# A change to a kernel

A Trainium2 kernel in Tile. Each change is traced through the code before it is run; then its result is given, and at the end why.

## The inputs

From the reference program:

~~~python
D_MODEL = 1024
BATCH = 1
SEQ = 512
DEPTH = 1
M_HEADS = 4
M_HEAD_DIM = 256
M_WIDTH = M_HEADS * M_HEAD_DIM
M_CHUNK = 64
CONV_WIDTH = 4
N_HEADS = 8
N_KV_GROUPS = 2
N_HPG = N_HEADS // N_KV_GROUPS
N_HEAD_DIM = 64
N_WIDTH = N_HEADS * N_HEAD_DIM
N_KV_WIDTH = N_KV_GROUPS * N_HEAD_DIM
CMP_BLOCK = 32
CMP_STRIDE = 16
CMP_HIDDEN = 128
SEL_BLOCK = 64
SEL_TOPK = 16
WINDOW = 512
Q_BLOCK = 128
ROPE_THETA = 500000.0
ROPE_DIM = N_HEAD_DIM // 4
NORM_EPS = 1e-6
NEG = -1e30
FORCE = 1e9
IN_SPLITS = (
    ("m_q", M_WIDTH), ("m_k", M_WIDTH), ("m_v", M_WIDTH), ("m_o", M_WIDTH), ("m_z", M_WIDTH),
    ("m_i", M_HEADS), ("m_f", M_HEADS),
    ("n_q", N_WIDTH), ("n_kc", N_KV_WIDTH), ("n_vc", N_KV_WIDTH),
    ("n_ks", N_KV_WIDTH), ("n_vs", N_KV_WIDTH), ("n_kw", N_KV_WIDTH), ("n_vw", N_KV_WIDTH),
    ("n_g", 3 * N_HEADS), ("n_z", N_WIDTH),
    ("g_a", D_MODEL), ("g_b", D_MODEL),
)
IN_WIDTH = sum(w for _, w in IN_SPLITS)
~~~

The reference program's inputs, by name, type and shape:

~~~text
x: float32 [1, 512, 1024]
positions: int32 [1, 512]
norm_g: float32 [1, 1024]
w_in: float32 [1, 1024, 8992]
conv_q_w: float32 [1, 4, 1024]
conv_q_b: float32 [1, 1024]
conv_k_w: float32 [1, 4, 1024]
conv_k_b: float32 [1, 1024]
b_igate: float32 [1, 4]
b_fgate: float32 [1, 4]
mh_norm_g: float32 [1, 1024]
cmp_pos_k: float32 [1, 32, 64]
cmp_w1_k: float32 [1, 2048, 128]
cmp_w2_k: float32 [1, 128, 64]
cmp_pos_v: float32 [1, 32, 64]
cmp_w1_v: float32 [1, 2048, 128]
cmp_w2_v: float32 [1, 128, 64]
b_nsa_gate: float32 [1, 24]
w_branch_a: float32 [1, 1024, 1024]
w_branch_b: float32 [1, 512, 1024]
w_out: float32 [1, 1024, 1024]
final_norm_g: float32 [1024]
~~~

## The kernel

This version passes the check below. Parts that the changes do not touch are left out, as marked.

~~~python
from collections import deque
import numpy as np
import concourse.bacc as _bacc
import concourse.bass as bass
import concourse.tile as tile
from concourse import mybir
from concourse._compat import with_exitstack
from concourse.bass_utils import run_bass_kernel_spmd
F32 = mybir.dt.float32
F32R = mybir.dt.float32r
I32 = mybir.dt.int32
AF = mybir.ActivationFunctionType
OP = mybir.AluOpType
AX = mybir.AxisListType.X
T = 512
D = 1024
NT = T // 128
ND = D // 128
EPS = 1e-6
BIG = 1e30
NEGINF = -3.0e38
FILL = 3
START_FILL = 12
LAG = 3
NORM_FILL = 30
MQ, MK, MV, MO, MZ, MI = 0, 1024, 2048, 3072, 4096, 5120
NQ, NKC, NVC, NKS, NVS, NKW, NVW = 5128, 5640, 5768, 5896, 6024, 6152, 6280
NG, NZ, GA, GB = 6408, 6432, 6944, 7968
NCMP = 31
CI, CTRI, CROT, CCAUS, CDM, CCM, CC01, CINV, CEND = np.cumsum(
    [0, 128, 128, 128, 512, 128, 128, 128, 8]
).tolist()
def _constants():
    c = np.zeros((128, CEND), np.float32)
    p = np.arange(128)
    c[:, CI : CI + 128] = np.eye(128)
    c[:, CTRI : CTRI + 128] = p[:, None] <= p[None, :]
    for base in (0, 64):
        for i in range(8):
# ... lines 40 to 52 left out
def build(
    ctx, tc, x, positions, norm_g, w_in, conv_q_w, conv_q_b, conv_k_w, conv_k_b, b_igate,
    b_fgate, mh_norm_g, cmp_pos_k, cmp_w1_k, cmp_w2_k, cmp_pos_v, cmp_w1_v, cmp_w2_v,
    b_nsa_gate, w_branch_a, w_branch_b, w_out, final_norm_g, consts, out,
):
    nc = tc.nc
    ordered = {"act", "dve"}
    class Engine:
        def __init__(self, eng, name):
            self.eng, self.name = eng, name
        def __getattr__(self, op):
            fn = getattr(self.eng, op)
            def call(*args, **kw):
                ins = fn(*args, **kw)
                if self.name in ordered:
                    tc.keep_in_program_order(ins)
                return ins
            return call
    keep = tc.keep_in_program_order
    pe, pool = Engine(nc.tensor, "pe"), nc.gpsimd
    act, dve = Engine(nc.scalar, "act"), Engine(nc.vector, "dve")
    A = act.activation
    pers = ctx.enter_context(tc.tile_pool(name="pers", bufs=1))
    wp = ctx.enter_context(tc.tile_pool(name="wp", bufs=2))
    dram = ctx.enter_context(tc.tile_pool(name="dram", bufs=1, space=bass.MemoryType.DRAM))
    psum = ctx.enter_context(tc.tile_pool(name="psum", bufs=2, space=bass.MemoryType.PSUM))
    def bank(tag, bufs):
        return psum.tile([128, 512], F32, name=tag, tag=tag, bufs=bufs)
    PP = lambda: bank("pp", 3)
    PS = lambda: bank("ps", 2)
    PT = lambda: bank("pt", 2)
    PO = lambda: bank("po", 1)
    def f(ap):
        return ap.bitcast(F32)
    cpos = pers.tile([128, 32], F32, name="cpos")
    li = pers.tile([128, NT, 4], F32, name="li")
    lf = pers.tile([128, NT, 4], F32, name="lf")
    Fc = pers.tile([128, NT, 4], F32, name="Fc")
    rotR = pers.tile([128, 128], F32R, name="rotR")
    cst = pers.tile([128, CEND], F32, name="cst")
    ident = cst[:, CI : CI + 128]
    mhalf = pers.tile([128, 4], F32, name="mhalf")
    pool.memset(mhalf, -0.5)
    def rsqrt(pl, v, n, tag):
        r = pl.tile([128, n], F32, name=tag + "r", tag=tag + "r")
        t = pl.tile([128, n], F32, name=tag + "t", tag=tag + "t")
        pool.tensor_tensor(r, v, mhalf[:, :n], OP.pow)
        dve.tensor_tensor(t, v, r, OP.mult)
        dve.tensor_tensor(t, t, r, OP.mult)
        dve.tensor_scalar(t, t, -0.5, 1.5, OP.mult, OP.add)
        dve.tensor_tensor(r, r, t, OP.mult)
        return r
    def split(src, hi, lo, eng="a"):
        if eng == "a":
            A(hi, src, AF.Copy)
        elif eng == "p":
            pool.tensor_scalar(hi, src, 1.0, 1.0, OP.mult, OP.mult)
        else:
            dve.tensor_copy(hi, src)
        dve.tensor_tensor(lo, src, f(hi), OP.subtract)
    wv = w_in[0].rearrange("(k p) c -> p k c", p=128)
    def weights(src, eng="a"):
        nk, n = src.shape[1], src.shape[2]
        raw = wp.tile([128, nk, n], F32, name="wr", tag="wr", bufs=3)
        nc.sync.dma_start(raw, src)
        hi = wp.tile([128, nk, n], F32R, name="wh", tag="wh", bufs=4)
        lo = wp.tile([128, nk, n], F32R, name="wl", tag="wl", bufs=4)
        split(raw, hi, lo, eng)
        return hi, lo
    def wcols(c0):
        return weights(wv[:, :, c0 : c0 + 128])
    def wwide(view, c0):
        ws = [weights(view[:, k : k + 4, c0 : c0 + 256]) for k in (0, 4)]
        return (lambda k: ws[k // 4][0][:, k % 4, :]), (lambda k: ws[k // 4][1][:, k % 4, :])
    def mm3(ps, lh, ll, rh, rl, ks, start=True, stop=True):
        n = len(ks)
        for i, k in enumerate(ks):
            a, b, c, d = lh(k), ll(k), rh(k), rl(k)
            pe.matmul(ps, a, c, start=start and i == 0, stop=False)
            pe.matmul(ps, a, d, start=False, stop=False)
            pe.matmul(ps, b, c, start=False, stop=stop and i == n - 1)
    class Stream:
        def __init__(self, ahead):
            self.ahead, self.jobs, self.ready, self.cur = ahead, deque(), deque(), None
        def add(self, load, gen):
            self.jobs.append((load, gen))
        def fetch(self):
            while self.jobs and len(self.ready) < self.ahead:
                load, gen = self.jobs.popleft()
                self.ready.append((load(), gen))
        def step(self, n):
            while n:
                if self.cur is None:
                    self.fetch()
                    if not self.ready:
                        return
                    w, gen = self.ready.popleft()
                    self.cur = gen(w)
                    self.fetch()
                n -= 1
                if next(self.cur, self) is self:
                    self.cur = None
        def run(self, jobs=1):
            for _ in range(jobs):
                self.step(1)
                while self.cur is not None:
                    self.step(1)
        def drain(self):
            while self.cur is not None or self.jobs or self.ready:
                self.step(1)
    def passes(ps, lh, ll, rh, rl, nk):
        for k in range(nk):
            a, b, c, d = lh(k), ll(k), rh(k), rl(k)
            pe.matmul(ps, a, c, start=k == 0, stop=False)
            yield
            pe.matmul(ps, a, d, start=False, stop=False)
            yield
            pe.matmul(ps, b, c, start=False, stop=k == nk - 1)
            if k < nk - 1:
                yield
    def cols(c0, post, parts=1):
        def gen(w):
            ps = PP()
            n = T // parts
            for i in range(parts):
                ts = slice(i * n, i * n + n)
                yield from passes(
                    ps[:, ts], lambda k: w[0][:, k, :], lambda k: w[1][:, k, :],
                    lambda k: hTh[:, k, ts], lambda k: hTl[:, k, ts], ND,
                )
                if i < parts - 1:
                    yield
            post(ps)
# ... lines 186 to 188 left out
    def gate_ab(base, j):
        def post(ps):
            s = np0.tile([128, T], F32, name="sg", tag="sg", bufs=2)
            A(s, ps, AF.Tanh, scale=0.5)
            nc.sync.dma_start(gD[base, j], s)
        cols(base + j * 128, post)
    prm = pers.tile([128, 8, 11], F32, name="prm")
    gates = pers.tile([128, NT, 24], F32, name="gates")
    sel = pers.tile([128, 4], F32R, name="sel")
    cs = pers.tile([128, NT, 4], F32, name="cs")
    em = pers.tile([128, NT, 4], F32, name="em")
    lfs = pers.tile([128, NT, 4], F32, name="lfs")
    hTh = pers.tile([128, ND, T], F32R, name="hTh", tag="hTh")
    hTl = pers.tile([128, ND, T], F32R, name="hTl", tag="hTl")
    ghl = pers.tile([128, T], F32R, name="ghl")
    gate = pers.tile([128, NT, D], F32, name="gate", tag="gate")
    vD = dram.tile([128, NT, D], F32, name="vD")
    gD = {
        (b, j): dram.tile([128, T], F32, name=f"gD{b}_{j}") for b in (GA, GB) for j in range(ND)
    }
    nsa0 = tc.tile_pool(name="nsa0", bufs=1)
    np0 = nsa0.__enter__()
    vsw = np0.tile([128, NT, 2, 2, 2, 64], F32R, name="vsw")
    Ct = np0.tile([128, T], F32, name="Ct")
    St = np0.tile([128, T], F32, name="St")
    gp = np0.tile([128, NT, 32], F32, name="gp")
    tiny = np0.tile([128, 640], F32, name="tiny")
    posT = tiny[:, 256:260]
    wrp = tc.tile_pool(name="wrp", bufs=1, reuse_waits="tile")
    wr_ = wrp.__enter__()
    pairs = {(0, 0): "R0", (1, 0): "R1", (0, 1): "R2", (1, 1): "R3"}
    def quarter(view, i, j):
        qs = [wr_.tile([128, 2, 512], F32, name="R", tag=pairs[i, j], bufs=2) for _ in range(2)]
        for n, q in enumerate(qs):
            ks = slice(i * 4 + n * 2, i * 4 + n * 2 + 2)
            nc.sync.dma_start(q, view[:, ks, j * 512 : j * 512 + 512])
        return qs
    def next_matrix():
        pairs[0, 0], pairs[1, 0] = pairs[1, 0], pairs[0, 0]
    def quarters(view, order=((0, 0), (1, 0), (0, 1), (1, 1))):
        return {ij: quarter(view, *ij) for ij in order}
    vview = wv[:, :, MV : MV + D]
    def hilo(qs):
        out = []
        for q in qs:
            hi = wp.tile([128, 2, 512], F32R, name="wh", tag="wh", bufs=4)
            lo = wp.tile([128, 2, 512], F32R, name="wl", tag="wl", bufs=4)
            split(q, hi, lo)
            out.append((hi, lo))
        return out
    with tc.tile_pool(name="ph0", bufs=2, side="right") as p0, tc.tile_pool(
        name="small", bufs=1, side="right"
    ) as sp:
        SW = 288
        xts = [p0.tile([128, D], F32, name="xt", tag="xt", bufs=4) for _ in range(NT)]
        raw = sp.tile([128, ND, SW], F32, name="sraw")
        grow = p0.tile([128, D], F32, name="grow", bufs=1)
        keep(nc.scalar.dma_start(grow[96:97, :], norm_g))
        act.preload_act_table_set("natural_log_exp_and_others")
        ordered.add("pe")
        zero = p0.tile([128, 384], F32R, name="zero", bufs=1)
        dve.memset(f(zero), 0.0)
        dve.memset(grow[:96, :], 0.0)
        idle = PO()
        def warm(n):
            for _ in range(n):
                pe.matmul(idle[:, :256], zero[:, :128], zero[:, 128:], start=True, stop=True)
        warm(9)
        for hs in (slice(0, 512), slice(512, D)):
            nc.sync.dma_start(xts[0][:, hs], x[0, 0:128, hs])
        nc.sync.dma_start(cst[:, :CTRI], consts[:, :CTRI])
        nc.sync.dma_start(xts[1], x[0, 128:256, :])
        for k in (0, 4):
            ks = slice(k, k + 4)
            nc.sync.dma_start(raw[:, ks, 0:128], wv[:, ks, NVS : NVS + 128])
            nc.sync.dma_start(raw[:, ks, 128:280], wv[:, ks, NVW : NVW + 152])
            nc.sync.dma_start(raw[:, ks, 280:288], wv[:, ks, MI : MI + 8])
        for tb in range(2, NT):
            nc.sync.dma_start(xts[tb], x[0, tb * 128 : (tb + 1) * 128, :])
        one = p0.tile([128, 128], F32, name="one", bufs=1)
        pool.memset(one, 1.0)
        gB = []
        for hf in range(2):
            ps = PS()
            pe.matmul(ps, one[:97], grow[:97, hf * 512 : hf * 512 + 512], start=True, stop=True)
            gB.append(ps)
        warm(6)
        shi = sp.tile([128, ND, SW], F32R, name="shi")
        slo = sp.tile([128, ND, SW], F32R, name="slo")
        def small_hi(k, eng):
            ks = slice(k, k + 2)
            if eng == "a":
                A(shi[:, ks], raw[:, ks], AF.Copy)
            else:
                keep(pool.tensor_scalar(shi[:, ks], raw[:, ks], 1.0, 1.0, OP.mult, OP.mult))
        def small_lo(k):
            ks = slice(k, k + 2)
            dve.tensor_tensor(slo[:, ks], raw[:, ks], f(shi[:, ks]), OP.subtract)
        ssq = p0.tile([128, NT + 1], F32, name="ssq", bufs=1)
        rs = []
        def squares(tb):
            sq = p0.tile([128, D], F32, name="sq", tag="sq", bufs=1)
            for n in range(1 if tb else 2):
                hs = slice(0, D) if tb else slice(n * 512, n * 512 + 512)
                part = ssq[:, NT * n + tb : NT * n + tb + 1]
                A(sq[:, hs], xts[tb][:, hs], AF.Square, accum_out=part, scale=D**-0.5)
        def factor(tb):
            v = p0.tile([128, 1], F32, name="v", tag="v", bufs=4)
            r = p0.tile([128, 1], F32, name="r", tag="r", bufs=4)
            rs.append(r)
            keep(pool.tensor_scalar(v, ssq[:, tb : tb + 1], EPS, None, OP.add))
            if tb == 0:
                keep(pool.tensor_tensor(v, v, ssq[:, NT : NT + 1], OP.add))
            keep(pool.tensor_tensor(r, v, mhalf[:, 0:1], OP.pow))
        def stats(tb):
            squares(tb)
            factor(tb)
        bif = sp.tile([128, 8], F32, name="bif")
        bng = sp.tile([128, 24], F32, name="bng")
        for j in (0, 1):
            for base in (GA, GB):
                gate_ab(base, j)
        def evacuate(tb, ps):
            pv = ps[:, 0:256].rearrange("p (b g d) -> p b g d", b=2, g=2)
            for b in range(2):
                split(pv[:, b], vsw[:, tb, b, :, 0, :], vsw[:, tb, b, :, 1, :])
            dve.tensor_tensor(gp[:, tb, 0:24], ps[:, 256:280], bng, OP.add)
            dve.tensor_tensor(gp[:, tb, 24:32], ps[:, 280:288], bif, OP.add)
        stats(0)
        blk = [slice(tb * 128, tb * 128 + 128) for tb in range(NT)]
        banks = {}
        def normed(tb, hf):
            hs = slice(hf * 512, hf * 512 + 512)
            xv = xts[tb][:, hs]
            dve.scalar_tensor_tensor(xv, xv, rs[tb][:, 0:1], gB[hf], OP.mult, OP.mult)
        def turned(tb, hf, bank):
            for k in range(4):
                o = hf * 512 + k * 128
                pe.transpose(bank[:, k * 128 : (k + 1) * 128], xts[tb][:, o : o + 128], ident)
            banks[tb, hf] = bank.rearrange("p (k t) -> p k t", k=4)
        def high(tb, hf):
            A(hTh[:, hf * 4 : hf * 4 + 4, blk[tb]], banks[tb, hf], AF.Copy)
        def whole(tb, hf):
            q = gate[:, tb // 2 * 2 + hf].rearrange("p (k t) -> p k t", k=4)
            A(q[:, :, tb % 2 * 128 : tb % 2 * 128 + 128], banks[tb, hf], AF.Copy)
        def low(tb, hf):
            ks = slice(hf * 4, hf * 4 + 4)
            dve.tensor_tensor(
                hTl[:, ks, blk[tb]], banks[tb, hf], f(hTh[:, ks, blk[tb]]), OP.subtract
            )
        sums = {}
        def some_of(tb, kind, ks, stop=False):
            ks = list(ks)
            start = tb not in sums
            if start:
                sums[tb] = PP()
            for k in ks:
                l = (hTl if kind == "lh" else hTh)[:, k, blk[tb]]
                r = (slo if kind == "hl" else shi)[:, k, :]
                pe.matmul(
                    sums[tb][:, :SW], l, r, start=start and k == ks[0], stop=stop and k == ks[-1]
                )
        lo4, hi4 = range(4), range(4, 8)
        normed(0, 0)
        turned(0, 0, PT())
        warm(3)
        normed(0, 1)
        turned(0, 1, PT())
        stats(1)
        small_hi(0, "p")
        high(0, 0)
        high(0, 1)
        small_hi(2, "a")
        warm(4)
        low(0, 0)
        normed(1, 0)
        turned(1, 0, PP())
        some_of(0, "hh", lo4)
        normed(1, 1)
        turned(1, 1, idle)
        low(0, 1)
        small_hi(6, "p")
        high(1, 0)
        high(1, 1)
        small_hi(4, "a")
        small_lo(0)
        small_lo(2)
        low(1, 0)
        low(1, 1)
        some_of(0, "lh", lo4)
        some_of(1, "hh", lo4)
        some_of(0, "hh", hi4)
        some_of(0, "lh", hi4)
        some_of(1, "hh", hi4)
        some_of(0, "hl", lo4)
        some_of(1, "hl", lo4)
        some_of(1, "lh", lo4)
        some_of(1, "lh", hi4)
        whole(0, 0)
        whole(0, 1)
        stats(2)
        small_lo(6)
        small_lo(4)
        some_of(0, "hl", (6, 7, 4, 5), stop=True)
        some_of(1, "hl", (6, 7, 4, 5), stop=True)
        whole(1, 0)
        whole(1, 1)
        stats(3)
        nc.sync.dma_start(bif[:, 0:4], b_igate[0].partition_broadcast(128))
        nc.sync.dma_start(bif[:, 4:8], b_fgate[0].partition_broadcast(128))
        nc.sync.dma_start(bng, b_nsa_gate[0].partition_broadcast(128))
        for hf in range(2):
            normed(2, hf)
            turned(2, hf, PT())
        three = idle, PS()
        for hf in range(2):
            normed(3, hf)
            turned(3, hf, three[hf])
        vq = quarters(vview, ((0, 0), (1, 0)))
        for tb in (2, 3):
            for hf in range(2):
                high(tb, hf)
                low(tb, hf)
            if tb == 2:
                evacuate(0, sums[0])
        w1 = hilo(vq[0, 0])
        evacuate(1, sums[1])
        for tb in (3, 2):
            for hf in (1, 0):
                whole(tb, hf)
        for tb in (2, 3):
            some_of(tb, "hh", lo4)
            some_of(tb, "hl", lo4)
            some_of(tb, "hh", hi4)
            some_of(tb, "hl", hi4)
            some_of(tb, "lh", lo4)
            some_of(tb, "lh", hi4, stop=True)
        ordered.discard("pe")
        evacuate(2, sums[2])
        stream.fetch()
        vq.update(quarters(vview, ((0, 1), (1, 1))))
        evacuate(NT - 1, sums[3])
        sp.tile([128, 120], F32, name="pad")
    wino = tc.tile_pool(name="wino", bufs=1, reuse_waits="tile")
    wn = wino.__enter__()
    parts = {
        k: (wn.tile([128, 4, 256], F32R, name=k + "h"), wn.tile([128, 4, 256], F32R, name=k + "l"))
        for k in ("S2", "S3", "S1", "S4")
    }
    for i, k in enumerate(("A11", "A12", "A21", "A22")):
        r, c = slice(i // 2 * 256, i // 2 * 256 + 256), slice(i % 2 * 4, i % 2 * 4 + 4)
        parts[k] = hTh[:, c, r], hTl[:, c, r]
    def token_sums():
        a11, a12, a21, a22 = (gate[:, q].rearrange("p (k t) -> p k t", k=4) for q in range(4))
        t = dve.tensor_tensor
# ... lines 444 to 448 left out
        yield
        split(c, *parts["S2"])
        split(a, *parts["S3"])
        yield
        split(b, *parts["S1"])
        split(d, *parts["S4"])
    def plus(dst, a, b, held=lambda ins: ins):
        for d, x, y in zip(dst, a, b):
            held(dve.tensor_tensor(d, x, y, OP.add))
        return dst
    def product(banks, k, ws, start=True, tbs=(0, 1), cs=slice(0, 512)):
        ah, al = parts[k]
        for tb in tbs:
            ts = slice(tb * 128, tb * 128 + 128)
            for c in range(4):
                wh, wl = (w[:, c % 2, cs] for w in ws[c // 2])
                first, last = start and c == 0, c == 3
                m = lambda l, r, first=False, last=False: pe.matmul(
                    banks[tb][:, cs], l, r, start=first, stop=last, skip_group_check=True
                )
                m(ah[:, c, ts], wh, first)
                m(ah[:, c, ts], wl)
                m(al[:, c, ts], wh, False, last)
    WS = lambda: [wn.tile([128, 2, 512], F32, name="T", tag="T", bufs=4) for _ in range(2)]
    def winograd(qs, target, sink, between=(), w1=None):
        between = dict(between)
        def keep(banks, tag):
            out = []
            for tb, b in enumerate(banks):
                t = wn.tile([128, 512], F32, name=tag, tag=f"{tag}{tb}")
                A(t, b, AF.Copy)
                out.append(t)
            return out
        def finish(j, half, banks, kept, op):
            for i in range(2):
                tb = half * 2 + i
                t = target(j, tb)
                dve.tensor_tensor(t, banks[i], kept[i], op)
                sink(j, tb, t)
        def do(name):
            for fn in between.get(name, ()):
                fn()
        b11, b21, b12, b22 = qs[0, 0], qs[1, 0], qs[0, 1], qs[1, 1]
        X = [PS() for _ in range(2)]
        product(X, "A11", w1 or hilo(b11))
        do("P1")
        a = keep(X, "ka")
        Z = [PP() for _ in range(2)]
        w2 = hilo(b21)
# ... lines 498 to 508 left out
        do("P6")
        z = keep(X, "kz")
        w7 = hilo(t3)
        t4 = plus(t2, t2, b21)
        product(X, "S3", w7, False)
        do("P7")
        w = keep(X, "kw")
        w4 = hilo(t4)
        t1 = plus(WS(), b11, b12)
# ... lines 518 to 521 left out
        Y = [PT() for _ in range(2)]
# ... lines 523 to 527 left out
    def staged(j, tb):
        return wn.tile([128, 512], F32, name="cq", tag="cq", bufs=2)
    def part(j, tb):
        return gate[:, tb, j * 512 : j * 512 + 512]
    def v_out(j, tb, t):
        if t.space == bass.MemoryType.PSUM:
            c = staged(j, tb)
            A(c, t, AF.Copy)
            t = c
        nc.sync.dma_start(vD[:, tb, j * 512 : j * 512 + 512], t)
    def o_out(j, tb, t):
        A(part(j, tb), t, AF.Tanh, scale=0.5)
    zt = []
    def z_out(j, tb, t):
        if not zt:
            zt.append(wn.tile([128, D], F32, name="zt", tag="zt"))
        u = zt[0][:, tb % 2 * 512 : tb % 2 * 512 + 512]
        A(u, t, AF.Tanh, scale=0.5)
        dve.scalar_tensor_tensor(u, u, 1.0, t, OP.add, OP.mult)
        g = part(j, tb)
        dve.scalar_tensor_tensor(g, g, 1.0, u, OP.add, OP.mult)
    def params():
        nc.sync.dma_start(cst[:, CTRI:], consts[:, CTRI:])
        rows = wn.tile([128, D], F32, name="zt", tag="zt")[:11]
        crow = tiny[:32, 384:512]
        pi = tiny[:4, 512:640].bitcast(I32)
        nc.sync.dma_start(pi, positions[0].rearrange("(a b) -> a b", a=4))
        nc.sync.dma_start(crow[0:16, :], cmp_pos_k[0].rearrange("(a b) d -> a (b d)", b=2))
        nc.sync.dma_start(crow[16:32, :], cmp_pos_v[0].rearrange("(a b) d -> a (b d)", b=2))
        r0 = 0
        for a in (conv_q_w, conv_q_b, conv_k_w, conv_k_b, mh_norm_g):
            src = a[0] if len(a.shape) == 3 else a
            nc.sync.dma_start(rows[r0 : r0 + src.shape[0], :], src)
            r0 += src.shape[0]
        yield
        pool.tensor_scalar(rotR, cst[:, CROT : CROT + 128], 1.0, 1.0, OP.mult, OP.mult)
        ps = PP()
        for k in range(8):
# ... lines 566 to 574 left out
    def angles():
        ang = tiny[:, 0:64].rearrange("p (i b j) -> p i b j", i=2, b=NT)
        kk = tiny[:, 64:128].rearrange("p (i b j) -> p i b j", i=2, b=NT)
        sc = tiny[:, 128:192].rearrange("p (i b j) -> p i b j", i=2, b=NT)
        inv = cst[:, CINV : CINV + 8]
        for i in range(2):
            dve.tensor_tensor(
# ... lines 582 to 585 left out
        MAGIC = 12582912.0
# ... lines 587 to 596 left out
        pads = wn.tile([128, D], F32, name="zt", tag="zt")
# ... lines 598 to 602 left out
        for g in range(2):
            for o in (0, 8):
                dve.tensor_copy(cpad[:, :, g, o : o + 8], sc[:, 1])
                dve.tensor_copy(spad[:, :, g, o : o + 8], sc[:, 0])
        A(gates, gp[:, :, 0:24], AF.Tanh, scale=0.5)
        dve.tensor_scalar(gates, gates, 0.5, 0.5, OP.mult, OP.add)
        dve.tensor_copy(li, gp[:, :, 24:28])
        fa = tiny[:, 260:276].rearrange("p (b h) -> p b h", b=NT)
        fe = tiny[:, 276:292].rearrange("p (b h) -> p b h", b=NT)
        fz = tiny[:, 292:308].rearrange("p (b h) -> p b h", b=NT)
        fq = tiny[:, 308:324].rearrange("p (b h) -> p b h", b=NT)
        A(fa, gp[:, :, 28:32], AF.Abs)
        A(fe, fa, AF.Exp, scale=-1.0)
        dve.tensor_scalar(fz, fe, 2.0, None, OP.add)
# ... lines 617 to 623 left out
        dve.tensor_tensor(fz, fa, fz, OP.mult)
        dve.scalar_tensor_tensor(lf, gp[:, :, 28:32], 0.0, fz, OP.min, OP.subtract)
        yield
        for src, dst in ((cpad, Ct), (spad, St)):
# ... lines 628 to 632 left out
            A(dst, ps, AF.Copy)
    sums = token_sums()
    step = lambda: next(sums, None)
    job = stream.run
    more = params()
    load = lambda: next(more)
    turn = angles()
    winograd(vq, staged, v_out, {
        "P1": (step,), "t3": (job,), "t2": (job, load), "P2": (step,), "w6": (job, step, job),
        "P6": (ordered.clear,), "P7": (lambda: next(more, None),), "P4": (lambda: next(turn),), "P5": (lambda: next(turn, None),),
    }, w1)
    next_matrix()
    winograd(quarters(wv[:, :, MO : MO + D]), part, o_out)
    for base in (GA, GB):
        gate_ab(base, 2)
    next_matrix()
    winograd(quarters(wv[:, :, MZ : MZ + D]), staged, z_out, {"P6": (job,), "P4": (job,)})
    wino.__exit__(None, None, None)
    wrp.__exit__(None, None, None)
# ... lines 652 to 655 left out
    nsa = tc.tile_pool(name="nsa", bufs=1)
    np_ = nsa.__enter__()
    KC = [np_.tile([128, 2, 2, 32], F32R, name=f"KC{g}") for g in range(2)]
    VC = [np_.tile([128, 2, 2, 64], F32R, name=f"VC{g}") for g in range(2)]
    rp = tc.tile_pool(name="rope", bufs=2)
    rpp = rp.__enter__()
    yb_pool = tc.tile_pool(name="ybp", bufs=1, side="right")
    ybp = yb_pool.__enter__()
    ybh = ybp.tile([128, 4, T], F32R, name="ybh")
    ybl = ybp.tile([128, 4 * T + 264], F32R, name="ybl")[:, : 4 * T]
# ... lines 666 to 668 left out
    def silu2(dst, ps, pl, tag, bufs=2):
        t = pl.tile([128, T], F32, name="sl", tag=tag, bufs=bufs)
        A(t, ps, AF.Tanh, scale=0.5)
        dve.scalar_tensor_tensor(dst, t, 1.0, ps, OP.add, OP.mult)
    def rope_a(ps):
        h = rpp.tile([128, T], F32R, name="rh", tag="rh")
        l = rpp.tile([128, T], F32R, name="rl", tag="rl")
        split(ps, h, l)
        a = rpp.tile([128, T], F32, name="ra", tag="ra")
        dve.tensor_tensor(a, ps, Ct, OP.mult)
        return h, l, a
    def rope_b(h, l, a):
        pr = PP()
        pe.matmul(pr, rotR, h, start=True, stop=False)
        pe.matmul(pr, rotR, l, start=False, stop=True)
        b = rpp.tile([128, T], F32, name="rb", tag="rb", bufs=1)
        dve.tensor_tensor(b, pr, St, OP.mult)
        dve.tensor_tensor(a, a, b, OP.add)
        return a
    cmp_pool = tc.tile_pool(name="cmp", bufs=1, side="right")
    cp = cmp_pool.__enter__()
    Xs, W1, W2, roped = [], [], [], {}
    for i, (w1, w2) in enumerate(((cmp_w1_k, cmp_w2_k), (cmp_w1_v, cmp_w2_v))):
        W1.append(cp.tile([128, 16, 128], F32, name=f"w1t{i}"))
        W2.append(cp.tile([128, 2, 64], F32, name=f"w2t{i}"))
    def blocks(i):
        def post(ps):
            w1, w2 = ((cmp_w1_k, cmp_w2_k), (cmp_w1_v, cmp_w2_v))[i]
            nc.sync.dma_start(W1[i], w1[0].rearrange("(j q) h -> q j h", q=128))
            for g in range(2):
                nc.sync.dma_start(W2[i][:, g, :], w2[0])
            Z = cp.tile([128, 2, 256], F32, name=f"Z{i}")
            for g in range(2):
# ... lines 702 to 708 left out
            X = cp.tile([128, 16, 2, 32], F32, name=f"X{i}")
# ... lines 710 to 719 left out
    def hidden(i):
        ph = PS()
        for j in range(16):
            pe.matmul(
# ... lines 724 to 726 left out
        u = cp.tile([128, 64], F32, name=f"u{i}")
        u2 = cp.tile([128, 64], F32, name=f"u2{i}")
# ... lines 729 to 736 left out
    def compress_k(hd):
        pk = PS()
        pe.matmul(pk[:, 0:64], W2[0].rearrange("p g d -> p (g d)"), hd, start=True, stop=True)
        for g in range(2):
            for hh in range(2):
                s = slice(hh * 64, hh * 64 + 64)
                split(pk[s, g * 32 : g * 32 + 32], KC[g][s, 0, hh, :], KC[g][s, 1, hh, :])
    def compress_v(hd):
        pk = PS()
        pe.matmul(pk[:64, 0:64], hd, W2[1][:, 0, :], start=True, stop=True)
        for g in range(2):
            for hh in range(2):
                s = slice(hh * 32, hh * 32 + 32)
                split(pk[g * 32 : g * 32 + 32, 0:64], VC[g][s, hh, 0, :], VC[g][s, hh, 1, :])
            dve.tensor_copy(VC[g][64:128], f(VC[g][0:64]))
    KK = [[np_.tile([128, 2, T], F32R, name=f"k{g}{i}") for i in range(2)] for g in range(2)]
    def keys(b, k):
        for g in range(2):
            s = slice(g * 64, g * 64 + 64)
            o = slice((1 - g) * 64, (1 - g) * 64 + 64)
            kh, kl = KK[g][0][:, b], KK[g][1][:, b]
            A(kh[s, :], k[s, :], AF.Copy)
            dve.tensor_tensor(kl[s, :], k[s, :], f(kh[s, :]), OP.subtract)
            nc.sync.dma_start(f(kh[o, :]), f(kh[s, :]))
            nc.sync.dma_start(f(kl[o, :]), f(kl[s, :]))
    heads = {}
    def queries(c):
        def post(ps):
            roped["q", c] = rope_a(ps)
        cols(NQ + c * 128, post)
    def query_heads(c):
        H, L, a = roped.pop(("q", c))
        q = rope_b(H, L, a)
        Th = []
        for hh in range(2):
            s = slice(hh * 64, hh * 64 + 64)
            o = slice((1 - hh) * 64, (1 - hh) * 64 + 64)
            t = rpp.tile([128, T], F32R, name="Th", tag=f"Th{hh}")
            A(t[s, :], q[s, :], AF.Copy)
            dve.tensor_tensor(t[o, :], q[s, :], f(t[s, :]), OP.subtract)
            Th.append(t)
        heads[c] = H, L, Th
    def kpost(b):
        def post(ps):
            roped["k", b] = rope_a(ps)
        return post
    outs = {}
    def zpath(c):
        def post(ps):
            oc = outs.pop(c)
            nz = rpp.tile([128, T], F32, name="nz", tag="z", bufs=1)
            silu2(nz, ps, rpp, "slt", 1)
            dve.scalar_tensor_tensor(oc, oc, 0.5, nz, OP.mult, OP.mult)
            split(oc, ybh[:, c, :], ybl[:, c, :])
        cols(NZ + c * 128, post)
    queries(0)
    later = [(base, j) for j in range(3, ND) for base in (GA, GB)]
    def some(n):
        for base, j in later[:n]:
            gate_ab(base, j)
        del later[:n]
# ... lines 798 to 804 left out
    def mgate():
        pool.memset(f(ghl), 0.0)
        pool.memset(f(sel), 0.0)
        for o in (0, 32):
            keep(dve.tensor_copy(sel[o : o + 4, :], ident[0:4, 0:4]))
        ones = np_.tile([128, 128], F32, name="ones")
        pool.memset(ones, 1.0)
        dve.memset(lfs[:, 0], 0.0)
        for tb in range(1, NT):
# ... lines 814 to 816 left out
        fl = lambda t: t.rearrange("p b h -> p (b h)")
        pe.matmul(pg[:, 0:16], cst[:, CTRI : CTRI + 128], fl(lf), start=True, stop=False)
        pe.matmul(pg[:, 0:16], ones, fl(lfs), start=False, stop=True)
        dve.tensor_copy(Fc, pg[:, 0:16].rearrange("p (b h) -> p b h", b=NT))
        dve.tensor_tensor(cs, li, Fc, OP.subtract)
        yield
        pc = PP()
        for tb in range(NT):
            pe.transpose(pc[:4, tb * 128 : tb * 128 + 128], cs[:, tb], ident)
        gx = rpp.tile([4, T], F32, name="gx", tag="rb", bufs=1)
        cT = rpp.tile([4, T], F32, name="cT", tag="z", bufs=1)
        dve.tensor_copy(cT, pc[:4, :])
        dve.tensor_tensor_scan(gx, cT, cT, 0.0, OP.max, OP.max)
        split(gx, ghl[0:4, :], ghl[32:36, :], "d")
        for _ in range(4):
            yield
        pm = PP()
        for tb in range(NT):
# ... lines 835 to 852 left out
    ap_ = tc.tile_pool(name="att", bufs=2)
    at = ap_.__enter__()
    causal = cst[:, CCAUS : CCAUS + 512]
    POFF = [0, 128, 384, 768]
    KOFF = [0, 512, 896, 1152]
    gv = gates.rearrange("p b (h r) -> p b h r", r=3)
    cm = cst[:, CCM : CCM + 128].rearrange("p (b n) -> p b n", b=NT)
    c01 = cst[:, CC01 : CC01 + 128].rearrange("p (b n) -> p b n", b=NT)
    comp = {}
    def compressed(c):
        g = c // 2
        H, L, _ = heads[c]
        psc = PP()
        kcv = KC[g].rearrange("p i g n -> p (i g n)")
        for qb in range(NT):
            qs, o = slice(qb * 128, qb * 128 + 128), qb * 128
            pe.matmul(psc[:, o : o + 128], H[:, qs], kcv, start=True, stop=False)
            pe.matmul(psc[:, o : o + 64], L[:, qs], kcv[:, 0:64], start=False, stop=True)
        sc = at.tile([128, NT, 2, 32], F32, name="sc", tag="sc", bufs=1)
        mx = at.tile([128, 8, 8], F32, name="mx", tag="mx")[:, 0, :]
# ... lines 873 to 896 left out
        pc = at.tile([128, T], F32R, name="pc", tag="pc", bufs=1)
# ... lines 898 to 900 left out
    def softmax_block(c, hh, b, qb, pss, P, st):
        n = (qb + 1) * 128
        pv = P[:, POFF[qb] : POFF[qb] + n]
        dve.tensor_tensor_reduce(
            out=pv, in0=pss, in1=causal[:, 512 - n : 512], scale=-0.125,
            scalar=-NEGINF, op0=OP.add, op1=OP.min, accum_out=st[:, 0, qb : qb + 1],
        )
        A(pv, pv, AF.Exp, bias=st[:, 0, qb : qb + 1], scale=-1.0, accum_out=st[:, 1, qb : qb + 1])
    def score(c, hh, b, qb, pair):
        kh, kl = KK[c // 2]
        n = (qb + 1) * 128
        tq = heads[c][2][hh][:, qb * 128 : qb * 128 + 128]
        if qb == 0:
            if b == 0:
                pss = PS()
                pe.matmul(pss[:, :256], tq, kh[:, :, :128], start=True, stop=False)
                pe.matmul(pss[:, :256], tq, kl[:, :, :128], start=False, stop=True)
                for i in range(2):
                    softmax_block(c, hh, i, 0, pss[:, i * 128 : i * 128 + 128], *pair[i])
            return
        pss = PS()
        pe.matmul(pss[:, :n], tq, kh[:, b, :n], start=True, stop=False)
        pe.matmul(pss[:, :n], tq, kl[:, b, :n], start=False, stop=True)
        P, st = pair[b]
        softmax_block(c, hh, b, qb, pss[:, :n], P, st)
# ... lines 926 to 931 left out
    def ptrans(P, kb):
        n = 512 - kb * 128
        pt = PT()
        for qb in range(kb, NT):
            pe.transpose(
                pt[:, (qb - kb) * 128 : (qb - kb) * 128 + 128],
                P[:, POFF[qb] + kb * 128 : POFF[qb] + kb * 128 + 128], ident,
            )
        th = at.tile([128, 512], F32R, name="pth", tag="pth", bufs=3)
        tl = at.tile([128, 512], F32R, name="ptl", tag="ptl", bufs=3)
        split(pt[:, :n], th[:, :n], tl[:, :n])
        return th, tl
    def pvmul(c, b, kb, po, th, tl):
        n = 512 - kb * 128
        vl = vsw[:, kb, b, c // 2].rearrange("p h d -> p (h d)")
        pe.matmul(po[:, kb * 128 :], vl, th[:, :n], start=False, stop=False)
        pe.matmul(po[:, kb * 128 :], vl, tl[:, :n], start=False, stop=b == 1 and kb == 3)
    def collect(c, hh, po):
        s = slice(hh * 64, hh * 64 + 64)
        if hh == 0:
            outs[c] = at.tile([128, T], F32, name="oc", tag="oc")
        oc = outs[c]
        A(oc[s, :], po[64:128, :], AF.Copy)
        dve.tensor_tensor(oc[s, :], po[0:64, :], oc[s, :], OP.add)
        if hh == 1:
            zpath(c)
            stream.jobs.rotate(1)
    units = [(c, hh, b) for c in range(4) for hh in range(2) for b in range(2)]
    side = []
    def tick(n=FILL):
        stream.step(n)
        for gen in list(side):
            if next(gen, side) is side:
                side.remove(gen)
    def new_p():
        return (
            at.tile([128, 1280], F32, name="P", tag="P", bufs=3),
            at.tile([128, 8, NT], F32, name="st", tag="st", bufs=4),
        )
# ... lines 971 to 977 left out
    for i, (c, hh, b) in enumerate(units):
# ... lines 979 to 994 left out
        for kb in range(NT):
            tt = ptrans(cur[0], kb)
            tick()
            def apply(c=c, hh=hh, b=b, kb=kb, tt=tt):
                if b == 0 and kb == 0:
                    acc[0] = PO()
                    vc = VC[c // 2][:, hh].rearrange("p i d -> p (i d)")
                    pe.matmul(acc[0], vc, comp[c], start=True, stop=False)
                pvmul(c, b, kb, acc[0], *tt)
                if b == 1 and kb == 3:
                    collect(c, hh, acc[0])
# ... lines 1006 to 1018 left out
    yap = ctx.enter_context(tc.tile_pool(name="yap", bufs=1))
    yah = yap.tile([128, ND, T], F32R, name="yah", tag="yah")
    yal = yap.tile([128, ND, T], F32R, name="yal", tag="yal")
    sgp = ctx.enter_context(tc.tile_pool(name="sgp", bufs=3))
    mlp = tc.tile_pool(name="ml", bufs=1)
    mp = mlp.__enter__()
    later_only = cst[:, CDM : CDM + 128].unsqueeze(1).broadcast_to([128, NT, 128])
    qk, vv, ready = {}, {}, set()
    def conv(i, h, e):
        def post(ps):
            if e == 0:
                qk[i, h] = (
                    mp.tile([128, 2, T], F32R, name=f"qkh{i}", tag=f"qkh{i}"),
                    mp.tile([128, 2, T], F32R, name=f"qkl{i}", tag=f"qkl{i}"),
# ... lines 1033 to 1036 left out
            u = mp.tile([128, T], F32, name="u", tag="u", bufs=2)
            A(u, ps, AF.Identity, bias=w(4), scale=w(3))
            for s in (1, 2, 3):
                dve.scalar_tensor_tensor(u[:, s:], ps[:, : T - s], w(3 - s), u[:, s:], OP.mult, OP.add)
            th = mp.tile([128, T], F32, name="th", tag="th", bufs=1)
            A(th, u, AF.Tanh, scale=0.5)
            dve.scalar_tensor_tensor(u, th, 1.0, u, OP.add, OP.mult)
            split(u, hi[:, e], lo[:, e])
            ready.add((i, h, e))
        cols((MQ, MK)[i] + (h * 2 + e) * 128, post)
    def values(h):
        v = wp.tile([128, NT, 256], F32, name="wr", tag="wr", bufs=3)
        nc.sync.dma_start(v, vD[:, :, h * 256 : h * 256 + 256])
        vh = mp.tile([128, NT * 258 + 120], F32R, name="vh", tag="vh")[:, : NT * 258]
        vh = vh.rearrange("p (b d) -> p b d", b=NT)
        vl = mp.tile([128, NT, 256], F32R, name="vl", tag="vl")
        vv[h] = vh, vl
        pool.memset(f(vh[:, :, 256:257]), 1.0)
        pool.memset(f(vh[:, :, 257:258]), 0.0)
        split(v, vh[:, :, 0:256], vl)
    wav = w_branch_a[0].rearrange("(k p) c -> p k c", p=128)
    wbv = w_branch_b[0].rearrange("(k p) c -> p k c", p=128)
    wov = w_out[0].rearrange("(k p) c -> p k c", p=128)
    merged = []
    def branch(base, j, yh, yl, nk):
        def gen(w):
# ... lines 1063 to 1069 left out
            if base == GB:
                if not merged:
                    merged.append(pers.tile([128, ND, T], F32, name="mB", tag="hTh"))
                dve.scalar_tensor_tensor(merged[0][:, j], s, 1.0, ps, OP.add, OP.mult)
            else:
                keep(dve.scalar_tensor_tensor(s, s, 1.0, ps, OP.add, OP.mult))
                merge(j, s)
        def load():
            halves[base, j] = sgp.tile([128, T], F32, name="s", tag="s")
            nc.sync.dma_start(halves[base, j], gD[base, j])
            if nk == ND:
                return weights(wav[:, :, j * 128 : j * 128 + 128])
            if j % 2 == 0:
                halves["w"] = weights(wbv[:, :, j * 128 : j * 128 + 256])
            return halves["w"]
# ... lines 1085 to 1093 left out
    for h in range(4):
        (qh, ql), (kh, kl) = qk[0, h], qk[1, h]
        vh, vl = vv[h]
        pgb = PS()
        sl = sel[:, h : h + 1].broadcast_to([128, 128])
        pe.matmul(pgb, sl, ghl, start=True, stop=True)
        dg = mp.tile([128, T], F32, name="dg", tag="dg")
        dve.tensor_tensor(
# ... lines 1102 to 1104 left out
        Dm = mp.tile([128, 1280], F32, name="Dm", tag="Dm")
        for sb in range(NT):
            o, n = KOFF[sb], 512 - sb * 128
            bias = cs[:, sb, h : h + 1]
            A(Dm[:, o : o + 128], dg[:, sb * 128 : sb * 128 + 128], AF.Exp, bias=bias, scale=-1.0)
            if n > 128:
                A(Dm[:, o + 128 : o + n], pgb[:, (sb + 1) * 128 :], AF.Exp, bias=bias, scale=-1.0)
        Sh = mp.tile([128, 1280], F32R, name="Sh", tag="Sh")
        Sl = mp.tile([128, 1280], F32R, name="Sl", tag="Sl")
        for sb in range(NT):
            o, n = KOFF[sb], 512 - sb * 128
            pss = PS()
            ss = slice(sb * 128, sb * 128 + 128)
            mm3(
# ... lines 1119 to 1122 left out
            dve.scalar_tensor_tensor(dv, pss[:, :n], 0.015625, dv, OP.mult, OP.mult)
            split(dv, Sh[:, o : o + n], Sl[:, o : o + n])
            stream.step(6)
        num = mp.tile([128, NT, 258], F32, name="num", tag="num")
        bs = mp.tile([128, NT, 6], F32, name="bs", tag="bs")
        mv = mp.tile([128, NT, 2], F32, name="mv", tag="mv")
        for tb in range(NT):
            po = PO() if tb == 2 else PT()
            for sb in range(tb + 1):
                a = KOFF[sb] + (tb - sb) * 128
# ... lines 1133 to 1144 left out
        rho = mp.tile([128, NT], F32, name="rho", tag="rho")
        va = mp.tile([128, NT], F32, name="va", tag="va")
# ... lines 1147 to 1154 left out
        for tb in range(NT):
# ... lines 1156 to 1166 left out
        for e in range(2):
            pt = PT()
            for tb in range(NT):
                pe.transpose(
# ... lines 1171 to 1180 left out
    with tc.tile_pool(name="fin", bufs=1, reuse_waits="tile") as fp:
        meh = fp.tile([128, ND, T], F32R, name="meh")
        mel = fp.tile([128, ND, T], F32R, name="mel")
        Sh_ = pers.tile([128, 4, 4, 256], F32R, name="mSh", tag="hTl")
        Sl_ = pers.tile([128, 4, 4, 256], F32R, name="mSl", tag="gate")
# ... lines 1186 to 1190 left out
        def merged_sums(i):
            a, b = merged[0][:, i], merged[0][:, i + 4]
            a1, a2, b1, b2 = a[:, :256], a[:, 256:], b[:, :256], b[:, 256:]
            dve.tensor_tensor(b2, a2, b2, OP.subtract)
            dve.tensor_tensor(a2, a1, a2, OP.subtract)
            dve.tensor_tensor(a1, b2, a1, OP.subtract)
            dve.tensor_tensor(b1, a1, b1, OP.add)
            sums_split(i, a, 0)
        def sums_split(i, t, c):
            split(
                t, Sh_[:, i, c : c + 2, :].rearrange("p s t -> p (s t)"),
                Sl_[:, i, c : c + 2, :].rearrange("p s t -> p (s t)"),
            )
        waiting = deque()
        def settle():
            j = waiting.popleft()
            m = merged[0][:, j]
            split(m, meh[:, j], mel[:, j])
            return j
        def merge(j, s):
            m = merged[0][:, j]
            keep(dve.tensor_tensor(m, s, m, OP.add))
            waiting.append(j)
            if len(waiting) > 1:
                k = settle()
                if k in (4, 5, 6):
                    merged_sums(k - 4)
# ... lines 1218 to 1220 left out
        def tiles(tag, bufs):
            return [fp.tile([128, 2, 512], F32, name=tag, tag=tag, bufs=bufs) for _ in range(2)]
        def load(i, j, ts):
            for n, t in enumerate(ts):
                ks = slice(i * 4 + n * 2, i * 4 + n * 2 + 2)
                nc.sync.dma_start(t, wov[:, ks, j * 512 : j * 512 + 512])
            return ts
        def added(ts, more):
            for t, m in zip(ts, more):
                pool.dma_start(t, m, accum_op=OP.add)
            return ts
# ... lines 1232 to 1236 left out
        stream.run()
        t3 = plus(tiles("T", 4), b12, b22, keep)
        stream.run()
        b21 = load(1, 0, tiles("R", 8))
        stream.run()
        t2 = plus(tiles("T", 4), t3, b11, keep)
        stream.run()
        w1 = hilo(b11)
# ... lines 1245 to 1251 left out
        xo = yap.tile([128, NT, D], F32, name="xo", tag="yah")
        for tb in range(NT):
            nc.sync.dma_start(xo[:, tb], x[0, tb * 128 : tb * 128 + 128, :])
        late = yap.tile([128, 8, 512], F32, name="late", tag="yal")
        fg = late[:, 6:8].rearrange("p a c -> p (a c)")
        nc.sync.dma_start(fg, final_norm_g.partition_broadcast(128))
        junk = pers.tile([128, ND, T], F32, name="junk", tag="hTh")
        fs = fp.tile([128, NT, 4], F32, name="fs")
        fb = fp.tile([128, NT], F32, name="fb")
        fr = fp.tile([128, NT], F32, name="fr")
        def aside(banks, n, j, half, scale):
            for i, bank in enumerate(banks):
                t, tb = late[:, n * 2 + i], half * 2 + i
                A(t, bank, AF.Copy, scale=scale)
                pool.dma_start(xo[:, tb, j * 512 : j * 512 + 512], t, accum_op=OP.add)
        def join(tb, cs, bank, scale=0.5):
            xv = xo[:, tb, cs]
            dve.scalar_tensor_tensor(xv, bank, scale, xv, OP.mult, OP.add)
        def square(tb, cs, n):
            j = junk[:, tb * 2 + n % 2, : cs.stop - cs.start]
            A(j, xo[:, tb, cs], AF.Square, accum_out=fs[:, tb, n : n + 1], scale=D**-0.5)
        def times(tb, cs):
            dve.tensor_tensor(xo[:, tb, cs], xo[:, tb, cs], fg[:, cs], OP.mult)
        def begin(tb):
            keep(pool.tensor_scalar(fb[:, tb : tb + 1], fs[:, tb, 0:1], EPS, None, OP.add))
        def more(tb, n):
            v = fb[:, tb : tb + 1]
            keep(pool.tensor_tensor(v, v, fs[:, tb, n : n + 1], OP.add))
        def factor(tb, n):
            more(tb, n)
            keep(pool.tensor_tensor(fr[:, tb : tb + 1], fb[:, tb : tb + 1], mhalf[:, 0:1], OP.pow))
        def store(tb, cs, queue=nc.sync):
            queue.dma_start(out[0, tb * 128 : tb * 128 + 128, cs], xo[:, tb, cs])
        def scaled(tb, cs, queue=nc.sync):
            A(xo[:, tb, cs], xo[:, tb, cs], AF.Copy, scale=fr[:, tb : tb + 1])
            store(tb, cs, queue)
        def both(tb, cs):
            xv = xo[:, tb, cs]
            dve.scalar_tensor_tensor(xv, xv, fr[:, tb : tb + 1], fg[:, cs], OP.mult, OP.mult)
        L, R = slice(0, 512), slice(512, 1024)
        def left(tb, bank):
            join(tb, L, bank)
            square(tb, L, 0)
            times(tb, L)
            begin(tb)
        X = [PS() for _ in range(2)]
        product(X, "M11", w1)
        aside(X, 0, 0, 0, 0.5)
        Z = [PP() for _ in range(2)]
# ... lines 1301 to 1306 left out
        V = [PT() for _ in range(2)]
# ... lines 1308 to 1321 left out
        Y = [PP() for _ in range(3)]
# ... lines 1323 to 1331 left out
        w3 = [
            tuple(wp.tile([128, 2, 512], F32R, name=t, tag=t, bufs=4) for t in ("wh", "wl"))
# ... lines 1334 to 1381 left out
_INS = (
# ... lines 1383 to 1386 left out
def kernel(**inputs):
# ... lines 1388 to 1390 left out
    aps = {
        k: nc.dram_tensor(k, a.shape, mybir.dt.from_np(a.dtype), kind="ExternalInput").ap()
        for k, a in arrays.items()
    }
    out = nc.dram_tensor("out", (1, T, D), F32, kind="ExternalOutput").ap()
# ... lines 1396 to 1400 left out
~~~

## The check

Each version is built for the chip and then run in the instruction-level simulator with its race detector on. The run must end, and the outputs must be finite and agree with the reference within bounds. A version can fail by a data race, a semaphore race, a deadlock, NaN or inf, wrong values, a read of memory that it has not written, or a refusal by the build. The simulator fills memory that was never written with NaN and refuses most reads of bytes that still belong to an earlier tile. Tile gives a tile its slot at its first write; tiles of one tag take their slots in the order in which the code first writes them, while other ready work may be reordered; a deadlock over slots is found when the kernel is built. The race detector takes semaphore waits and drains, with what follows from them, as order. Queue order serves between TensorE's matmuls and transposes, except in the row-tile case below; on another engine it does not order a compute instruction's write after an earlier compute instruction's read, whatever the distance. It also counts as data races, when nothing orders them, two engines on one PSUM bank and 32-partition quadrant, reads included; two matmuls from different row tiles of one tiling mode into one bank and quadrant; and two Pool instructions in which different Q7 cores both read or both write the same 16 partitions, the cores being counted from each operand's start partition. A wait on an engine's compute instruction covers its earlier compute instructions. Most reads of SBUF or PSUM bytes last written under another tensor's name are refused, padding included.

## Change 1, to the kernel above

~~~diff
--- before.py
+++ after.py
@@ -245,6 +245,7 @@
         grow = p0.tile([128, D], F32, name="grow", bufs=1)
         keep(nc.scalar.dma_start(grow[96:97, :], norm_g))
         act.preload_act_table_set("natural_log_exp_and_others")
+        keep(nc.scalar.dma_start(cst[:, :CTRI], consts[:, :CTRI]))
         ordered.add("pe")
         zero = p0.tile([128, 384], F32R, name="zero", bufs=1)
         dve.memset(f(zero), 0.0)
@@ -256,7 +257,6 @@
         warm(9)
         for hs in (slice(0, 512), slice(512, D)):
             nc.sync.dma_start(xts[0][:, hs], x[0, 0:128, hs])
-        nc.sync.dma_start(cst[:, :CTRI], consts[:, :CTRI])
         nc.sync.dma_start(xts[1], x[0, 128:256, :])
         for k in (0, 4):
             ks = slice(k, k + 4)
@@ -303,17 +303,14 @@
         def stats(tb):
             squares(tb)
             factor(tb)
-        bif = sp.tile([128, 8], F32, name="bif")
-        bng = sp.tile([128, 24], F32, name="bng")
+        bias = sp.tile([128, 32], F32, name="bias")
         for j in (0, 1):
             for base in (GA, GB):
                 gate_ab(base, j)
         def evacuate(tb, ps):
             pv = ps[:, 0:256].rearrange("p (b g d) -> p b g d", b=2, g=2)
-            for b in range(2):
-                split(pv[:, b], vsw[:, tb, b, :, 0, :], vsw[:, tb, b, :, 1, :])
-            dve.tensor_tensor(gp[:, tb, 0:24], ps[:, 256:280], bng, OP.add)
-            dve.tensor_tensor(gp[:, tb, 24:32], ps[:, 280:288], bif, OP.add)
+            split(pv, vsw[:, tb, :, :, 0, :], vsw[:, tb, :, :, 1, :])
+            dve.tensor_tensor(gp[:, tb], ps[:, 256:288], bias, OP.add)
         stats(0)
         blk = [slice(tb * 128, tb * 128 + 128) for tb in range(NT)]
         banks = {}
@@ -349,77 +346,83 @@
                     sums[tb][:, :SW], l, r, start=start and k == ks[0], stop=stop and k == ks[-1]
                 )
         lo4, hi4 = range(4), range(4, 8)
+        stats(1)
         normed(0, 0)
         turned(0, 0, PT())
         warm(3)
         normed(0, 1)
         turned(0, 1, PT())
-        stats(1)
         small_hi(0, "p")
+        small_hi(2, "a")
         high(0, 0)
-        high(0, 1)
-        small_hi(2, "a")
-        warm(4)
-        low(0, 0)
         normed(1, 0)
         turned(1, 0, PP())
+        high(0, 1)
+        normed(1, 1)
         some_of(0, "hh", lo4)
-        normed(1, 1)
         turned(1, 1, idle)
-        low(0, 1)
+        small_hi(4, "a")
         small_hi(6, "p")
         high(1, 0)
         high(1, 1)
-        small_hi(4, "a")
+        low(0, 0)
         small_lo(0)
+        low(0, 1)
         small_lo(2)
         low(1, 0)
         low(1, 1)
+        some_of(0, "hh", hi4)
         some_of(0, "lh", lo4)
         some_of(1, "hh", lo4)
-        some_of(0, "hh", hi4)
+        some_of(1, "hh", hi4)
         some_of(0, "lh", hi4)
-        some_of(1, "hh", hi4)
         some_of(0, "hl", lo4)
         some_of(1, "hl", lo4)
         some_of(1, "lh", lo4)
         some_of(1, "lh", hi4)
+        stats(2)
         whole(0, 0)
         whole(0, 1)
-        stats(2)
-        small_lo(6)
-        small_lo(4)
-        some_of(0, "hl", (6, 7, 4, 5), stop=True)
-        some_of(1, "hl", (6, 7, 4, 5), stop=True)
+        stats(3)
         whole(1, 0)
         whole(1, 1)
-        stats(3)
-        nc.sync.dma_start(bif[:, 0:4], b_igate[0].partition_broadcast(128))
-        nc.sync.dma_start(bif[:, 4:8], b_fgate[0].partition_broadcast(128))
-        nc.sync.dma_start(bng, b_nsa_gate[0].partition_broadcast(128))
+        for o, b in ((0, b_nsa_gate), (24, b_igate), (28, b_fgate)):
+            nc.sync.dma_start(bias[:, o : o + b.shape[1]], b[0].partition_broadcast(128))
+        vq = quarters(vview, ((0, 0), (1, 0)))
+        normed(2, 0)
+        turned(2, 0, PT())
+        high(2, 0)
+        small_lo(4)
+        some_of(0, "hl", (4, 5))
+        some_of(1, "hl", (4, 5))
+        small_lo(6)
+        some_of(0, "hl", (6, 7), stop=True)
+        some_of(1, "hl", (6, 7), stop=True)
+        normed(2, 1)
+        turned(2, 1, PT())
+        high(2, 1)
+        some_of(2, "hh", lo4)
+        normed(3, 0)
+        turned(3, 0, idle)
+        some_of(2, "hh", hi4)
+        normed(3, 1)
+        turned(3, 1, PS())
+        low(2, 0)
+        low(2, 1)
+        evacuate(0, sums[0])
         for hf in range(2):
-            normed(2, hf)
-            turned(2, hf, PT())
-        three = idle, PS()
-        for hf in range(2):
-            normed(3, hf)
-            turned(3, hf, three[hf])
-        vq = quarters(vview, ((0, 0), (1, 0)))
-        for tb in (2, 3):
-            for hf in range(2):
-                high(tb, hf)
-                low(tb, hf)
-            if tb == 2:
-                evacuate(0, sums[0])
+            high(3, hf)
+            low(3, hf)
         w1 = hilo(vq[0, 0])
         evacuate(1, sums[1])
         for tb in (3, 2):
             for hf in (1, 0):
                 whole(tb, hf)
         for tb in (2, 3):
-            some_of(tb, "hh", lo4)
+            if tb == 3:
+                some_of(tb, "hh", lo4)
+                some_of(tb, "hh", hi4)
             some_of(tb, "hl", lo4)
-            some_of(tb, "hh", hi4)
             some_of(tb, "hl", hi4)
             some_of(tb, "lh", lo4)
             some_of(tb, "lh", hi4, stop=True)
~~~

### Trace

1. The diff, hunk by hunk.
 - The load of `cst[:, :CTRI]` moves from the sync queue to the ACT queue, under `keep`.
 - `bif` [128,8] and `bng` [128,24] become one `bias` [128,32] in pool `small`. `evacuate` does one split over both branches and one add over 32 columns.
 - The body is reordered: `stats`, `small_hi`, `high`, `low`, `small_lo`, `whole` and the `some_of` calls. `warm(4)` goes. The bias loads and the first `vq` loads come earlier than block 2's work. `sums[2]` opens earlier. `turned(3, 1, PS())` replaces the `three` tuple. PSUM tags touched: `pp` (3), `ps` (2), `pt` (2), `po` (1).

2. The `cst` load. `CI`=0 and `CTRI`=128, so the 128 identity columns are written by `keep(nc.scalar.dma_start(cst[:, :CTRI], consts[:, :CTRI]))`. The first reader is `turned(0, 0, PT())`, later in the code, on the same tile name, so Tile records the dependence. The other half, `cst[:, CTRI:]`, is still written in `params`, and the columns are disjoint. Does an ACT-queue DMA hold up ACT? It waits on no producer, as this is the tile's first write. The Trainium skill (DMA) lists plain copies from ACT as HWDGE, so the form is legal.

3. The merged bias. Sources: `raw[:, ks, 128:280]` holds `NVW` (128 columns) and the 24 gate columns, and 280:288 holds the 8 columns from `MI`. So PSUM columns 256:280 are gates, 280:284 i, 284:288 f. `bias` gets nsa at 0:24, igate at 24:28, fgate at 28:32. Is `b.shape[1]` 24 and 4? The removed lines put `b_nsa_gate[0].partition_broadcast(128)` into a 24-wide tile and the other two into 4-wide slices, so yes. All 32 columns are written before `evacuate(0, sums[0])`, and `gp[:, tb]` is 32 wide. Bytes: 32 + 96 before, 128 now, so the `small` pool does not move.
 A later line, `bias = cs[:, sb, h : h + 1]`, rebinds the Python name that the closure reads. Every `evacuate` call comes before it, so the closure sees the tile.

4. The merged split. `pv` is [128,2,2,64] over 256 contiguous PSUM columns. `vsw[:, tb, :, :, 0, :]` has strides 256, 128, 1 with counts 2, 2, 64: three free dims, and the first two merge to 4 of step 128. The DVE subtract has one PSUM input (`src`) and one SBUF input, all starting at partition 0. That respects the one-PSUM-input limit which the Trainium skill (PSUM) states. The slots with index 0 and 1 get hi and lo as before; both branches are covered.

5. `stats(1)` ahead of `normed(0, 0)`. `squares(1)` reads raw `xts[1]`; the in-place `normed(1, 0)` is later. `stats(2)` and `stats(3)` also precede `normed(2, ·)` and `normed(3, ·)`. `rs` grows in order 0..3. `sq` has one slot, and its users are ACT instructions in code order, with Tile's waits for the reuse. Pool order is factor 0, factor 1, `small_hi(0)`, `small_hi(6)`, factor 2, factor 3, and each input is made by an earlier line.

6. Are operands written before each `some_of`?
 - `some_of(0, "hh", lo4)`: `shi` 0..3 from `small_hi(0)` and `small_hi(2)`, `hTh` from `high(0, 0)`; all earlier.
 - `some_of(0, "hh", hi4)`: `high(0, 1)`, `small_hi(4)`, `small_hi(6)`; earlier.
 - The `lh` calls of blocks 0 and 1 follow all four `low` calls. `hl` lo4 follows `small_lo(0)` and `small_lo(2)`.
 - `hl` (4,5) follows `small_lo(4)`, and (6,7) follows `small_lo(6)`.
 - `some_of(2, "hh", lo4)` follows `high(2, 0)`, and the hi4 half follows `high(2, 1)`.
 - In the closing loop, `low(2, ·)`, `high(3, ·)` and `low(3, ·)` are all earlier.

7. Sum completeness. `sums[0]`: hh 8, lh 8, hl 4+2+2 = 24, the last with `stop=True` on k=7. `sums[1]`: also 24. `sums[2]`: hh 4+4 early, then hl 8 and lh 8 in the loop. `sums[3]`: hh under `if tb == 3`, then hl 8, lh 8. Nothing is doubled or lost. `start` is set only on the first matmul of a new `tb`. Open groups lie in different banks (one PP tile each), so one `start` does not clear another's bits.

8. PSUM slots, with PE, ACT and DVE in code order. For these PSUM tiles, each first written by a TensorE matmul or transpose that reads only SBUF, a deadlock needs a new tile's first write ahead, in code, of an accessor of the tile it displaces.
 - `pp`: bank (1,0), `sums[0]`, `sums[1]`; then `sums[2]` displaces bank (1,0). Its last reader is `whole(1, 0)`, before the bias loads, hence earlier. `sums[3]` displaces `sums[0]`, whose last readers are in `evacuate(0, ...)`, placed before the final loop.
 - `pt`: `turned(2, 0)` displaces bank (0,0), last read by `whole(0, 0)`; `turned(2, 1)` displaces (0,1), last read by `whole(0, 1)`. Both are earlier.
 - `ps`: the two `gB` tiles fill it. `turned(3, 1, PS())` needs `gB[0]` free; its last reader is `normed(3, 0)`, two groups earlier. Even `normed(3, 1)` is earlier.
 - `po`: `idle` stays one tile. `turned(3, 0, idle)` overwrites bank (1,1) after `high(1, 1)`, `low(1, 1)` and `whole(1, 1)`.
 Every edge points back in code order, so no cycle forms.

9. Could interleaved readers collide? Banks (2,0), (2,1) and the idle bank are read by ACT `high`/`whole` and DVE `low`, and written by PE. Each pair shares one tile, and Tile serializes any two engines on one bank within a tensor. `whole(3, 1)` through `whole(2, 0)` read banks still live, since the next PT, PS and PO writers come later in code.

10. The `vq` move. It writes four fresh R0/R1 slots (two tags, two buffers) by sync DMAs that wait on nothing computed here. `hilo(vq[0, 0])` still comes after and takes two of four `wh` and `wl` slots; `stream.fetch()` follows as before. The removed `warm(4)` wrote only `idle` columns that no one reads before `turned(1, 1, idle)` overwrites all 512.

11. The left-out lines (`token_sums`, part of `winograd`, the `stream` definition) take `gate`, `hTh` and `hTl` with the same contents, and this diff does not touch them.

12. Weighing. No fault was found. The riskiest new access is the earlier opening of `sums[2]` in the third `pp` rotation while `sums[0]` and `sums[1]` are live; it is closed by `whole(1, 0)` standing before it. Next is the PS slot for block 3, closed by `normed(3, 0)`. The forecast is a pass, with the residual doubt on the builder's handling of the reordered queues.

Verdict before the run: it passes the check (chance of passing: 90 in 100).

### Result

The version passed the check.

## Why change 1 passed

A near version read memory that it had not written, or went out of bounds:

~~~text
RuntimeError: Attempt to read data for sbuf tensor hTh_80 (id: 19) accessed memory that's uninitialized
~~~

From that version to this one:

~~~diff
--- before.py
+++ after.py
@@ -389,6 +389,8 @@
         for o, b in ((0, b_nsa_gate), (24, b_igate), (28, b_fgate)):
             nc.sync.dma_start(bias[:, o : o + b.shape[1]], b[0].partition_broadcast(128))
+        vq = quarters(vview, ((0, 0), (1, 0)))
         normed(2, 0)
         turned(2, 0, PT())
+        high(2, 0)
         small_lo(4)
         some_of(0, "hl", (4, 5))
@@ -399,18 +401,17 @@
         normed(2, 1)
         turned(2, 1, PT())
+        high(2, 1)
         some_of(2, "hh", lo4)
-        three = idle, PS()
         normed(3, 0)
-        turned(3, 0, three[0])
+        turned(3, 0, idle)
         some_of(2, "hh", hi4)
         normed(3, 1)
-        turned(3, 1, three[1])
-        vq = quarters(vview, ((0, 0), (1, 0)))
-        for tb in (2, 3):
-            for hf in range(2):
-                high(tb, hf)
-                low(tb, hf)
-            if tb == 2:
-                evacuate(0, sums[0])
+        turned(3, 1, PS())
+        low(2, 0)
+        low(2, 1)
+        evacuate(0, sums[0])
+        for hf in range(2):
+            high(3, hf)
+            low(3, hf)
         w1 = hilo(vq[0, 0])
         evacuate(1, sums[1])
~~~

The delicate place is block 2's early opening. `some_of(2, "hh", lo4)` reads `hTh[:, k, blk[2]]` for k 0 to 3, columns 256:384, and `some_of(2, "hh", hi4)` reads k 4 to 7. Only `high(2, 0)` and `high(2, 1)` write those bytes under `hTh`. In this version both stand ahead of the first of these matmuls, each behind its own `turned`, so Tile sees a read after a write and makes TensorE wait for the ACT copy.

The near version had the two `hh` calls in the same early place, but left `high(tb, hf)` in the loop `for tb in (2, 3)` behind them. With no earlier write in the code there was nothing to wait for. Its message, an uninitialized read of `hTh_80`, fits that. It does not name the reading instruction, so `some_of(2, "hh", lo4)`, the first of the two in code, is the likely reader.

The rule comes from Tile's tracking of accesses in code order, together with the message: a write placed later in the code cannot feed the read. In the kernel before the change every `some_of` of block 2 stood after the `high` and `low` loop, which protected it. `low(2, 0)` and `low(2, 1)` may stay later, because `hh` does not read `hTl`, and block 2's `lh` calls come last.

The trace in hindsight. The forecast was right. Step 6 decided it: "`some_of(2, "hh", lo4)` follows `high(2, 0)`, and the hi4 half follows `high(2, 1)`", which is the very order the near version lacked. No step that the verdict rests on fails; step 12's "third `pp` rotation" is a miscount, since `sums[2]` is the fourth `pp` tile and takes the first reused slot, as step 8 has it. The counts hold on recount: 24 matmuls per block (8 `hh`, 8 `lh`, 8 `hl`), 32 + 96 = 128 bytes of bias, three `pp` slots with `sums[2]` fourth in line. Step 12 ranked the `pp` slot of `sums[2]` as the riskiest access; the near run shows that the `hTh` operand of the same call was the place that broke. Step 11 set aside left-out lines that this change does not edit. The pass settles the closing doubt about the reordered queues for this build and simulator only; a chip was not run.

To carry over. When a change moves a block's matmuls ahead of a loop that prepared their operands, check for each operand slice that its writing call stands earlier in the code, since Tile orders a read only behind writes already traced.
